# A change to a kernel

A Trainium2 kernel in Tile for eight cores. Each change is traced through the code before it is run; then its result is given, and at the end why.

## The inputs

From the reference program:

~~~python
D_MODEL = 1024
BATCH = 1
SEQ = 4096
DEPTH = 1
MIX_WIDTH = D_MODEL
GLA_HEADS = 4
GLA_WIDTH = MIX_WIDTH // 2
GLA_DV = GLA_WIDTH // GLA_HEADS
GLA_DK = GLA_DV // 2
GLA_QK = GLA_HEADS * GLA_DK
GLA_GATE_RANK = 16
GLA_GATE_NORM = 16.0
GDN_HEADS = 4
GDN_WIDTH = MIX_WIDTH - GLA_WIDTH
GDN_DK = GDN_WIDTH // GDN_HEADS
GDN_DV = GDN_DK
CONV_WIDTH = 4
CHUNK = 64
LN_EPS = 1e-5
RMS_EPS = 1e-6
ALPHA = (2.0 * DEPTH) ** 0.25
BETA_INIT = (8.0 * DEPTH) ** -0.25
IN_SIZES = (
    GLA_QK,
    GLA_QK,
    GLA_WIDTH,
    GLA_GATE_RANK,
    GLA_WIDTH,
    3 * GDN_WIDTH,
    GDN_HEADS,
    GDN_HEADS,
    GDN_WIDTH,
)
IN_COLS = sum(IN_SIZES)
kernel_name = 'hymba_gla_gdn_deepnorm_adaln'
_first_inputs = setup_float32
_narrow_inputs = setup_float32
~~~

The reference program's inputs, by name, type and shape, before any split over the cores:

~~~text
x: bfloat16 [1, 4096, 1024]
c: bfloat16 [1, 1024]
w_ada: bfloat16 [1, 1024, 3072]
b_ada: bfloat16 [1, 3072]
w_in: bfloat16 [1, 1024, 3608]
gla_w_gate_up: bfloat16 [1, 16, 256]
gla_b_gate: bfloat16 [1, 256]
gla_norm_w: bfloat16 [1, 128]
gdn_conv_w: bfloat16 [1, 4, 1536]
gdn_a_log: bfloat16 [1, 4]
gdn_dt_bias: bfloat16 [1, 4]
gdn_norm_w: bfloat16 [1, 128]
w_out: bfloat16 [1, 1024, 1024]
ln_w: bfloat16 [1, 1024]
ln_b: bfloat16 [1, 1024]
~~~

## The kernel

This version passes the check below. Parts that the changes do not touch are left out, as marked.

~~~python
import numpy as np
import ml_dtypes
from concourse import bass, mybir
from concourse.libnrt import PhysicalAddress, get_dma_mask_from_physical, logical_to_physical_core_id
from concourse.kernels.custom_comms.mesh import tile_mesh_allgather_device, tile_mesh_alltoall_device
BF = mybir.dt.bfloat16
F32 = mybir.dt.float32
AF = mybir.ActivationFunctionType
OP = mybir.AluOpType
GROUPS = [list(range(8))]
ALPHA = 2.0 ** 0.25
MESH = ("core_a", "core_b", "hbm")
LEVELS = (2, 4, 8, 16, 32, 64)
def input_shard_spec():
    return {"w_ada": (None, None, MESH), "b_ada": (None, MESH)}
def _const_table():
    r = np.arange(128)
    p, f = r[:, None], r[None, :]
    eye = (p == f).astype(np.float32)
    cols = [
        ("I", eye),
        ("TRI", (p <= f).astype(np.float32)),
# ... lines 23 to 41 left out
def kernel(tc, ins, outs):
# ... lines 43 to 53 left out
    with es:
# ... lines 55 to 59 left out
        drp = es.enter_context(tc.tile_pool(name="drp", bufs=1, space=bass.MemoryType.DRAM))
        psB = es.enter_context(tc.psum_pool(name="psB", bufs=3))
        psC = es.enter_context(tc.psum_pool(name="psC", bufs=2))
        cnt = [0]
        def pa(shape=(128, 512), dt=F32):
            cnt[0] += 1
            return psA.tile(list(shape), dt, name=f"pa{cnt[0]}", tag="mm")
        def pb(shape=(128, 512), dt=F32):
            cnt[0] += 1
            return psB.tile(list(shape), dt, name=f"pb{cnt[0]}", tag="mx")
        def pc_(shape=(128, 512), dt=F32):
            cnt[0] += 1
            return psC.tile(list(shape), dt, name=f"pc{cnt[0]}", tag="mc")
        mm = nc.tensor.matmul
        act = nc.scalar.activation
        V = nc.vector
        G = nc.gpsimd
        I32 = mybir.dt.int32
        def bc(ap2, n):
            return ap2.unsqueeze(1).broadcast_to([128, n, ap2.shape[1]])
        def sb(x):
            return x.unsqueeze(2).broadcast_to([128, 4, 128])
        tiny = cpool.tile([128, 128], BF, name="tiny")
        V.memset(tiny[:], 0.0)
        ct = cpool.tile([128, table.shape[1]], BF, name="ct")
        nc.sync.dma_start(out=tiny[0:8, :], in_=ins["c"][0, :].rearrange("(k p) -> k p", p=128))
        nc.scalar.dma_start(out=ct[:, 0:128], in_=table_d[:, 0:128])
        nc.scalar.dma_start(out=tiny[8:11, :], in_=ins["b_ada"][0, :].rearrange("(t p) -> t p", p=128))
        nc.scalar.dma_start(out=tiny[12:60, :], in_=ins["gdn_conv_w"][0].rearrange("j (c p) -> j c p", p=128))
        wada = hp.tile([128, 8, 384], BF, name="wada", tag="scr")
        nc.sync.dma_start(out=wada[:, 0:4], in_=ins["w_ada"][0, 0:512].rearrange("(k p) n -> p k n", p=128))
        nc.sync.dma_start(out=wada[:, 4:8], in_=ins["w_ada"][0, 512:1024].rearrange("(k p) n -> p k n", p=128))
        nw = cpool.tile([128, 2], BF, name="nw")
        def C(n):
            o, w = offs[n]
            return ct[:, o : o + w]
        I = C("I")
        halo = hp.tile([128, 1024], BF, name="halo", tag="attT0")
        G.memset(halo[:], 0.0)
        xs = []
        def load_x(h):
            xt = cpool.tile([128, 2, 1024], BF, name=f"xt{h}")
            xs.append(xt)
            base = pid_sp * 256 + h * 2048
            nc.sync.dma_start(
                out=xt[:], in_=ins["x"][0, bass.ds(base, 256), :].rearrange("(t p) n -> p t n", p=128)
            )
        flag = cpool.tile([128, 1], F32, name="flag")
        for h in range(2):
            hb = (pid_gp * 256 + (h * 2048 + 4093)) % 4096
            G.dma_start(out=halo[4 * h + 1 : 4 * h + 4, :], in_=ins["x"][0, bass.ds(hb, 3), :])
        G.dma_start(out=flag[:], in_=flags_d[bass.ds(pid_gp, 1), :, :].rearrange("a p o -> p (a o)"))
        load_x(0)
        win = ins["w_in"][0].rearrange("(k p) n -> p k n", p=128)
        def wload(name, a, n):
            t = wpool.tile([128, 8, n], BF, name=name, tag=name)
            nc.sync.dma_start(out=t[:], in_=win[:, :, a : a + n])
            return t
        w_k = wload("w_k", 2064, 512)
        nc.sync.dma_start(out=ct[:, 128:], in_=table_d[:, 128:])
        wsm = wpool.tile([128, 8, 128], BF, name="wsm")
# ... lines 121 to 123 left out
        gup = wpool.tile([128, 256], BF, name="gup")
        V.memset(gup[:], 0.0)
        nc.scalar.dma_start(out=gup[0:16, :], in_=ins["gla_w_gate_up"][0])
        nc.scalar.dma_start(out=gup[64:65, :], in_=ins["gla_b_gate"][0:1, :])
        hd = cpool.tile([128, 8], BF, name="hd")
        nc.scalar.dma_start(out=hd[:, 0:4], in_=ins["gdn_a_log"][0, :].partition_broadcast(128))
        nc.scalar.dma_start(out=hd[:, 4:8], in_=ins["gdn_dt_bias"][0, :].partition_broadcast(128))
        w_q = wload("w_q", 1552, 512)
        w_vv = wload("w_vv", 2576, 512)
# ... lines 133 to 135 left out
        load_x(1)
        nc.scalar.dma_start(out=nw[:, 0:1], in_=ins["gla_norm_w"][0, :].unsqueeze(1))
        nc.scalar.dma_start(out=nw[:, 1:2], in_=ins["gdn_norm_w"][0, :].unsqueeze(1))
        w_og = wpool.tile([128, 2, 8, 512], BF, name="w_og", tag="w_og")
        nc.sync.dma_start(out=w_og[:, 0], in_=win[:, :, 1040:1552])
        nc.sync.dma_start(out=w_og[:, 1], in_=win[:, :, 3096:3608])
        wo = wpool.tile([128, 8, 1024], BF, name="wout")
        nc.sync.dma_start(out=wo[:], in_=ins["w_out"][0].rearrange("(k p) n -> p k n", p=128))
        ptn = pb((128, 128), BF)
        nc.tensor.transpose(out=ptn[:], in_=tiny[:], identity=I)
        tinyT = cpool.tile([128, 64], F32, name="tinyT")
        V.tensor_copy(out=tinyT[:], in_=ptn[:, 0:64])
        c_sb = cpool.tile([128, 8], BF, name="c_sb")
        V.tensor_copy(out=c_sb[:], in_=ptn[:, 0:8])
        convf = tinyT[:, 12:60].rearrange("p (j c) -> p j c", j=4)
        pm = pb()
        for t in range(3):
            for k in range(8):
                mm(pm[:, t : t + 1], lhsT=wada[:, k, t * 128 : (t + 1) * 128], rhs=c_sb[:, k : k + 1],
                   start=(k == 0), stop=(k == 7))
        mod_m = cpool.tile([128, 3], F32, name="mod_m")
        V.tensor_tensor(out=mod_m[:], in0=pm[:, 0:3], in1=tinyT[:, 8:11], op=OP.add)
        mod = cpool.tile([128, 8, 3], F32, name="mod")
        tile_mesh_allgather_device(tc, mod[:], mod_m[:], "R p f -> S p R f", replica_groups=GROUPS)
        dg = wpool.tile([128, 12, 4, 128], BF, name="dg", tag="dg")
        def diag(cs):
            for c in cs:
                for j in range(4):
                    V.tensor_scalar(out=dg[:, c, j, :], in0=I, scalar1=convf[:, j, c : c + 1], scalar2=None, op0=OP.mult)
        nwh = cpool.tile([128, 2], F32, name="nwh")
        V.tensor_scalar(out=nwh[:], in0=nw[:], scalar1=0.5, scalar2=None, op0=OP.mult)
        n1 = {}
        for s in LEVELS[:-1]:
            n1[s] = wpool.tile([128, 8, 128], BF, name=f"n1_{s}")
            G.tensor_copy(out=n1[s][:], in_=bc(I, 8))
        n1[64] = wpool.tile([128, 8, 64], BF, name="n1_64")
        sbd = wpool.tile([128, 2, 2, 2, 128], BF, name="sbd")
        G.memset(sbd[:], 0.0)
        qbd = wpool.tile([128, 2, 2, 256], BF, name="qbd")
        G.memset(qbd[:], 0.0)
        nexpa = cpool.tile([128, 4], F32, name="nexpa")
        act(nexpa[:], hd[:, 0:4], AF.Exp)
        V.tensor_scalar(out=nexpa[:], in0=nexpa[:], scalar1=-1.0, scalar2=None, op0=OP.mult)
        modf = mod[:].rearrange("p r t -> p (r t)")
        sc1 = cpool.tile([128, 8], F32, name="sc1")
        V.tensor_scalar(out=sc1[:], in0=modf[:, 8:16], scalar1=1.0, scalar2=None, op0=OP.add)
        shf = modf[:, 0:8]
        def scale_wout():
            gcol = cpool.tile([128, 8], BF, name="gcol")
            V.tensor_scalar(out=gcol[:], in0=modf[:, 16:24], scalar1=1.0, scalar2=1.0 / ALPHA, op0=OP.add, op1=OP.mult)
            grep_ = hp.tile([128, 1024], BF, name="grep", tag="sil0")
            for n in range(2):
                pg = pc_()
                for q in range(4):
                    mm(pg[:, q * 128 : (q + 1) * 128], lhsT=gcol[:, n * 4 + q : n * 4 + q + 1].broadcast_to([128, 128]),
                       rhs=I, start=True, stop=True)
                act(grep_[:, n * 512 : (n + 1) * 512], pg[:], AF.Copy)
                yield
            for k in range(8):
                V.tensor_tensor(out=wo[:, k, :], in0=wo[:, k, :], in1=grep_[:], op=OP.mult)
                yield
        mhalf = hp.tile([128, 1], F32, name="mhalf")
        G.memset(mhalf[:], -0.5)
        def rsqrt(dst, x, shape):
            G.tensor_tensor(out=dst, in0=x, in1=mhalf[:, 0:1].broadcast_to([128] + list(shape)) if len(shape) == 1 else mhalf[:, 0:1].unsqueeze(1).broadcast_to([128] + list(shape)), op=OP.pow)
        st = [dict(), dict()]
        hTs = [hp.tile([128, 8, 260], BF, name=f"hT{h}") for h in range(2)]
        qkvT = hp.tile([128, 12, 256], BF, name="qkvT")
        glaqk = hp.tile([128, 2, 2, 256], BF, name="glaqk")
        def h_transpose(h):
            xt, hT = xs[h], hTs[h]
            for t in range(2):
# ... lines 208 to 210 left out
                for k in range(8):
                    o = hT[:, k, 4 + t * 128 : 4 + (t + 1) * 128]
                    if t == 0:
                        V.tensor_scalar(out=o, in0=px[:, k, :], scalar1=sc1[:, k : k + 1], scalar2=shf[:, k : k + 1],
                                        op0=OP.mult, op1=OP.add)
                    else:
                        act(o, px[:, k, :], AF.Identity, bias=shf[:, k : k + 1], scale=sc1[:, k : k + 1])
                yield
            if h == 0:
# ... lines 220 to 222 left out
                hh = cpool.tile([128, 8, 8], F32, name="hh")
                V.tensor_tensor(out=hh[:], in0=ph[:], in1=sc1[:].unsqueeze(2).broadcast_to([128, 8, 8]), op=OP.mult)
                V.tensor_tensor(out=hh[:], in0=hh[:], in1=shf.unsqueeze(2).broadcast_to([128, 8, 8]), op=OP.add)
                st[0]["h_last"] = V.tensor_scalar(out=hT[:, :, 0:4], in0=hh[:, :, 0:4], scalar1=flag[:], scalar2=None,
                                                  op0=OP.mult)
                V.tensor_copy(out=hTs[1][:, :, 0:4], in_=hh[:, :, 4:8])
                yield
        def qkv_part(h, order):
            hT = hTs[h]
            pend = []
            def conv(c, r0, r1):
                pc = pa((128, 2, 256))
                for e, r in ((0, r0), (1, r1)):
                    for j in range(4):
                        mm(pc[:, e, :], lhsT=dg[:, c + e, j, :], rhs=r[:, 1 + j : 257 + j],
                           start=(j == 0), stop=(j == 3))
                th = dp.tile([128, 2, 256], BF, name=f"th{h}_{c}", tag="th")
                act(th[:], pc[:], AF.Tanh, scale=0.5)
                V.scalar_tensor_tensor(out=qkvT[:, c : c + 2, :], in0=th[:], scalar=1.0, in1=pc[:],
                                       op0=OP.add, op1=OP.mult)
                if c < 8:
                    sq = hp.tile([128, 2, 256], BF, name=f"sq{h}_{c}", tag=f"sq{c}")
                    G.tensor_tensor(out=sq[:], in0=qkvT[:, c : c + 2, :], in1=qkvT[:, c : c + 2, :], op=OP.mult)
                    st[h][f"sq{c}"] = sq
            for c in order:
                raws = []
                for e in range(2):
# ... lines 250 to 254 left out
                    raw = dp.tile([128, 260], BF, name=f"raw{h}_{c + e}", tag=f"raw{e}")
                    act(raw[:], pr[:], AF.Copy)
                    raws.append(raw)
                    yield
# ... lines 259 to 264 left out
        def gqk(h):
            S, hT = st[h], hTs[h]
            for i, o in ((1, 256), (0, 0)):
                pt = pa((128, 2, 256))
                for g in range(2):
                    for k in range(8):
                        mm(pt[:, g, :], lhsT=w_gqk[:, k, o + g * 128 : o + (g + 1) * 128], rhs=hT[:, k, 4:260],
                           start=(k == 0), stop=(k == 7))
                    if g == 0:
                        yield
                act(glaqk[:, i], pt[:], AF.Copy)
                yield
        def vproj(h):
            S, hT = st[h], hTs[h]
            if h == 0:
                vt = hp.tile([128, 2, 512], BF, name="vt0")[:]
            else:
                dgl = wpool.tile([128, 12, 4, 128], BF, name="dgl", tag="dg")[:].rearrange("p a b c -> p (a b c)")
# ... lines 283 to 285 left out
            for t in range(2):
                pv = pa()
                for k in range(8):
                    mm(pv[:], lhsT=hT[:, k, 4 + t * 128 : 4 + (t + 1) * 128], rhs=w_v[:, k, :], start=(k == 0), stop=(k == 7))
                    if k == 3:
                        yield
                act(vt[:, t, :], pv[:], AF.Copy)
                yield
        def ogproj(h):
            S, hT = st[h], hTs[h]
            if h == 0:
                sil = hp.tile([128, 2, 2, 512], BF, name="sil0", tag="sil0")[:]
            else:
                sil = late["ln"][:, 0:4, :].rearrange("p (a b) n -> p a b n", a=2)
            S["sil"] = sil
            for t in range(2):
                for e in range(2):
# ... lines 303 to 308 left out
                    th = dp.tile([128, 512], BF, name=f"tg{h}_{e}_{t}", tag="th")
# ... lines 310 to 312 left out
        def small_gates(h):
            S, hT = st[h], hTs[h]
            ps = pa()
            for k in range(8):
                mm(ps[:, 0:256], lhsT=wsm[:, k, :], rhs=hT[:, k, 4:260], start=(k == 0), stop=(k == 7))
            smT = hp.tile([128, 256], BF, name=f"smT{h}", tag="smT")
            act(smT[:], ps[:, 0:256], AF.Identity, bias=C("E64"))
            yield
            pab = pc_((128, 2, 8))
            for t in range(2):
                mm(pab[:, t, :], lhsT=smT[:, t * 128 : (t + 1) * 128], rhs=I[:, 32:40], start=True, stop=True)
            pz = pc_((128, 2, 256))
            for g in range(2):
                mm(pz[:, g, :], lhsT=gup[:, g * 128 : (g + 1) * 128], rhs=smT[:], start=True, stop=True)
            scr = hp.tile([128, 6160], BF, name=f"scr{h}", tag="scr")
            pos = [0]
            def carve(shape, dt):
                n = int(np.prod(shape)) * (2 if dt == F32 else 1)
                ap = scr[:, pos[0] : pos[0] + n]
                pos[0] += n
                assert pos[0] <= 6160
                if dt == F32:
                    ap = ap.bitcast(F32)
                if len(shape) > 1:
                    names = "abcd"[: len(shape)]
                    ap = ap.rearrange("p (" + " ".join(names) + ") -> p " + " ".join(names),
                                      **{k: v for k, v in zip(names, shape)})
                return ap
# ... lines 341 to 347 left out
            GT = carve([2, 4, 128], BF)
            S["GT"] = GT
            S["az"] = scr[:, 0:512].rearrange("p (a b c) -> p a b c", a=2, b=2)
            xa = dp.tile([128, 2, 4], F32, name=f"xa{h}", tag="xa")
            V.tensor_tensor(out=xa[:], in0=pab[:, :, 0:4], in1=bc(hd[:, 4:8], 2), op=OP.add)
            tb = dp.tile([128, 2, 4], F32, name=f"tb{h}", tag="tb")
            act(tb[:], pab[:, :, 4:8], AF.Tanh, scale=0.5)
# ... lines 355 to 359 left out
            sp = dp.tile([128, 8], F32, name=f"sp{h}", tag="sp")
            V.scalar_tensor_tensor(out=sp[:], in0=xa[:].rearrange("p t h -> p (t h)"), scalar=0.0, in1=az[:, 512:520],
                                   op0=OP.max, op1=OP.add)
            gb = dp.tile([128, 2, 4], BF, name=f"gb{h}", tag="gb")
            V.tensor_tensor(out=gb[:], in0=sp[:].rearrange("p (t h) -> p t h", t=2), in1=bc(nexpa[:], 2), op=OP.mult)
            gf = gb[:].rearrange("p t h -> p (t h)")
            gf32 = dp.tile([128, 8], F32, name=f"gf32{h}", tag="gf32")
# ... lines 367 to 369 left out
            be = dp.tile([128, 2, 4], F32, name=f"be{h}", tag="be")
# ... lines 371 to 378 left out
            yield
            pd = pc_((128, 3, 8))
            for i, m in enumerate(("TRI", "ONES", "SU")):
                mm(pd[:, i, :], lhsT=C(m), rhs=gf, start=True, stop=True)
            ed = dp.tile([128, 3, 2, 4], F32, name=f"ed{h}", tag="ed")
# ... lines 384 to 386 left out
            for t in range(2):
                pD = pc_((128, 4, 128))
                mm(pD[:], lhsT=I, rhs=bc(C("NEGL"), 4), start=True, stop=False)
                for hh in range(4):
                    mm(pD[:, hh, :], lhsT=GT[:, t, hh, :], rhs=C("SU"), start=False, stop=(hh == 3))
                L = hp.tile([128, 4, 128], BF, name=f"L{h}{t}", tag=f"L{t}")
# ... lines 393 to 395 left out
            for t in range(2):
                pT = pc_((128, 4, 128))
                mm(pT[:], lhsT=I, rhs=bc(C("NEGT"), 4), start=True, stop=False)
                mm(pT[:], lhsT=C("SU"), rhs=GT[:, t], start=False, stop=True)
                LT = hp.tile([128, 4, 128], BF, name=f"LT{h}{t}", tag=f"LT{t}")
                act(LT[:], pT[:], AF.Exp)
                S["LT"].append(LT)
                pE = pc_((128, 4, 128))
                mm(pE[:], lhsT=C("ONES"), rhs=GT[:, t], start=True, stop=True)
                Et = hp.tile([128, 4, 128], BF, name=f"E{h}{t}", tag=f"E{t}")
# ... lines 406 to 412 left out
            def fl(t):
                return t.rearrange("p g t -> p (g t)")
# ... lines 415 to 418 left out
            dec = hp.tile([128, 2, 2], F32, name=f"dec{h}", tag=f"dec{h}")
# ... lines 420 to 422 left out
        def gla_local(h):
            S = st[h]
# ... lines 425 to 430 left out
            if h == 0:
                attT = hp.tile([128, 1024], BF, name="attT0", tag="attT0")[:].rearrange("p (a b c) -> p a b c", a=2, b=4)
                qb = hp.tile([128, 2, 256], BF, name="qb0")[:]
                upd = hp.tile([128, 2, 2, 128], BF, name="upd0")[:]
            else:
                sl1 = S["slot1"]
                attT = sl1[:, 2048:3072].rearrange("p (a b c) -> p a b c", a=2, b=4)
# ... lines 438 to 444 left out
            for t in range(2):
                ts = slice(t * 128, (t + 1) * 128)
                pt = pc_((128, 4, 128))
                for g in range(2):
                    mm(pt[:, 2 * g : 2 * g + 2, :], lhsT=kp[:, g, ts], rhs=qbd[:, g, :, ts], start=True, stop=True)
                V.tensor_tensor(out=attT[:, t], in0=pt[:], in1=bc(C("TRI"), 4), op=OP.mult)
            yield
            pkt = pc_((128, 2, 2, 128), BF)
            for t in range(2):
                for g in range(2):
                    nc.tensor.transpose(out=pkt[:, t, g, :], in_=kd[:, g, t * 128 : (t + 1) * 128], identity=I)
            kdT = S["az"]
            act(kdT, pkt[:], AF.Copy)
            yield
            for t in range(2):
                pu = pc_((128, 2, 256))
                for g in range(2):
                    mm(pu[:, g, :], lhsT=kdT[:, t, g, :], rhs=vt[:, t, g * 256 : (g + 1) * 256], start=True, stop=True)
                act(upd[0:64, t], pu[0:64, :, 0:128], AF.Copy)
                act(upd[64:128, t], pu[64:128, :, 128:256], AF.Copy)
            yield
            dec = S["dec"]
            EX = hp.tile([128, 8, 228], BF, name=f"EX{h}", tag="EX")
            S["EX"] = EX
            dd = dp.tile([128, 2], F32, name=f"dd{h}", tag="dd")
# ... lines 470 to 479 left out
        GX = hp.tile([128, 2, 8, 128], BF, name="GX")
        Z = hp.tile([128, 8, 128], BF, name="Z")[:]
        mix0 = hp.tile([128, 8192], BF, name="mix0", tag="mix0")
        RHS = mix0[:, 0:2048].rearrange("p (a b c) -> p a b c", a=2, b=4)
        qE = hp.tile([128, 2, 4, 128], BF, name="qE")
        GA, X = GX[:, 0], GX[:, 1]
        def split(tl, s, par):
            return tl.rearrange("p q (b e s) -> p q b e s", e=2, s=s)[:, :, :, par, :]
        def slots(h):
            S = st[h]
            S["slot0"] = wpool.tile([128, 8, 512], BF, name="slot0", tag="w_q")[:].rearrange("p a b -> p (a b)")
            S["slot1"] = wpool.tile([128, 8, 512], BF, name="slot1", tag="w_k")[:].rearrange("p a b -> p (a b)")
        def gdn_local(h):
            S = st[h]
            ed, be = S["ed"], S["be"]
            if h == 0:
                KQ = mix0[:, 2048:4096].rearrange("p (a b c) -> p a b c", a=2, b=4)
                UW = mix0[:, 4096:6144].rearrange("p (a b c) -> p a b c", a=2, b=4)
                MTQ = mix0[:, 6144:8192].rearrange("p (a b c) -> p a b c", a=2, b=4)
            else:
                sl0, sl1 = S["slot0"], S["slot1"]
                KQ = sl0[:, 0:2048].rearrange("p (a b c) -> p a b c", a=2, b=4)
                UW = sl0[:, 2048:4096].rearrange("p (a b c) -> p a b c", a=2, b=4)
                MTQ = sl1[:, 0:2048].rearrange("p (a b c) -> p a b c", a=2, b=4)
            if h == 0:
                BM = hp.tile([128, 4, 256], BF, name="BM0")[:]
            else:
                BM = S["dgl"][:, 1024:2048].rearrange("p (a b) -> p a b", a=4)
            B0, M0 = BM[:, :, 0:128], BM[:, :, 128:256]
            MT, QpT = MTQ[:, :, :, 0:128], MTQ[:, :, :, 128:256]
            S["KQ"], S["UW"], S["MT"], S["QpT"], S["B0"] = KQ, UW, MT, QpT, B0
            pss = pb((128, 2, 8))
            for c in (4, 6):
                for e in range(2):
# ... lines 514 to 516 left out
            ssk = dp.tile([128, 2, 4], F32, name=f"ssk{h}", tag="ssk")
            V.tensor_scalar(out=ssk[:], in0=pss[:, :, 4:8], scalar1=4e-6, scalar2=None, op0=OP.add)
            rk2 = dp.tile([128, 2, 4], F32, name=f"rk2{h}", tag="rk2")
            V.reciprocal(out=rk2[:], in_=ssk[:])
            brk2 = dp.tile([128, 2, 4], F32, name=f"brk2{h}", tag="brk2")
            V.tensor_tensor(out=brk2[:], in0=be[:], in1=rk2[:], op=OP.mult)
            nb = dp.tile([128, 2, 4], F32, name=f"nb{h}", tag="nb")
            V.tensor_scalar(out=nb[:], in0=brk2[:], scalar1=-1.0, scalar2=None, op0=OP.mult)
            for t in range(2):
                ts = slice(t * 128, (t + 1) * 128)
                pA = pb((128, 4, 128))
                for hh in range(4):
                    mm(pA[:, hh, :], lhsT=qkvT[:, 4 + hh, ts], rhs=qkvT[:, 4 + hh, ts], start=True, stop=True)
                L = S["L"][t]
                for hh in range(4):
                    V.scalar_tensor_tensor(out=L[:, hh, :], in0=pA[:, hh, :], scalar=nb[:, t, hh : hh + 1], in1=L[:, hh, :],
                                           op0=OP.mult, op1=OP.mult)
                V.tensor_tensor(out=GA[:, 4 * t : 4 * t + 4, :], in0=L[:], in1=bc(I, 4), op=OP.add)
                G.tensor_tensor(out=X[:, 4 * t : 4 * t + 4, :], in0=GA[:, 4 * t : 4 * t + 4, :], in1=bc(C("X1M"), 4), op=OP.mult)
                yield
            c2 = dp.tile([128, 2, 4], F32, name=f"c2{h}", tag="c2")
# ... lines 538 to 541 left out
            for t in range(2):
                pz1 = pb((128, 4, 128), BF)
                for p in range(4):
                    nc.tensor.transpose(out=pz1[:, p, :], in_=GA[:, 4 * t + p, :], identity=I)
                V.tensor_tensor(out=Z[:, 4 * t : 4 * t + 4, :], in0=pz1[:], in1=bc(C("Z1M"), 4), op=OP.mult)
                yield
            def side():
                for t in range(2):
                    ts = slice(t * 128, (t + 1) * 128)
                    pk = pb((128, 4, 128), BF)
                    for c in range(4):
                        nc.tensor.transpose(out=pk[:, c, :], in_=qkvT[:, 4 + c, ts], identity=I)
                    V.tensor_tensor(out=RHS[:, t, :, 128:256], in0=pk[:], in1=sb(c2[:, t, :]), op=OP.mult)
                    for hh in range(4):
                        act(KQ[:, t, hh, 0:128], pk[:, hh, :], AF.Copy, scale=ed[:, 2, t, hh : hh + 1])
                    yield
                for t in range(2):
                    ts = slice(t * 128, (t + 1) * 128)
                    pQ = pb((128, 4, 128))
                    for hh in range(4):
                        mm(pQ[:, hh, :], lhsT=qkvT[:, 4 + hh, ts], rhs=qkvT[:, hh, ts], start=True, stop=True)
                    V.tensor_tensor(out=KQ[:, t, :, 128:256], in0=pQ[:], in1=S["LT"][t][:], op=OP.mult)
                    G.tensor_tensor(out=qE[:, t], in0=qkvT[:, 0:4, ts], in1=S["E"][t][:], op=OP.mult)
                    yield
                pss = pb((128, 2, 4))
                for c in (0, 2):
                    for e in range(2):
# ... lines 569 to 571 left out
                epsq = hp.tile([128, 2, 4], F32, name=f"epsq{h}")
                V.tensor_scalar(out=epsq[:], in0=pss[:], scalar1=4e-6, scalar2=1e-6 * 128, op0=OP.add, op1=OP.mult)
                S["epsq"] = epsq
                rk = dp.tile([128, 2, 4], F32, name=f"rk{h}", tag="rk")
                rsqrt(rk[:], ssk[:], (2, 4))
                c1 = dp.tile([128, 2, 4], F32, name=f"c1{h}", tag="c1")
                V.scalar_tensor_tensor(out=c1[:], in0=be[:], scalar=0.5, in1=rk[:], op0=OP.mult, op1=OP.mult)
                yield
                for t in range(2):
                    ts = slice(t * 128, (t + 1) * 128)
                    pv = pb((128, 4, 128), BF)
                    for c in range(4):
                        nc.tensor.transpose(out=pv[:, c, :], in_=qkvT[:, 8 + c, ts], identity=I)
# ... lines 585 to 587 left out
            for s in LEVELS:
# ... lines 589 to 591 left out
                def odd(q0, q1):
                    return n1[s][:, q0:q1, :].unsqueeze(2) if last else split(n1[s][:], s, 1)[:, q0:q1]
                for t in range(2):
                    p1 = pb((128, 4, 64))
                    for p in range(4):
                        mm(p1[:, p, :], lhsT=GA[:, 4 * t + p, :], rhs=split(Z, s, 1)[:, 4 * t + p], start=True, stop=True)
                    V.tensor_tensor(out=odd(4 * t, 4 * t + 4), in0=p1[:].rearrange("p q (b s) -> p q b s", s=s), in1=lm, op=OP.mult)
                yield
                next(sd, None)
                for t in range(2):
                    p3 = pb((128, 4, 64))
                    for p in range(4):
                        q = 4 * t + p
                        mm(p3[:, p, :], lhsT=X[:, q, :], rhs=odd(q, q + 1)[:, 0], start=True, stop=True)
                    act(split(Z, s, 1)[:, 4 * t : 4 * t + 4], p3[:].rearrange("p q (b s) -> p q b s", s=s), AF.Copy)
                    if not last:
                        p2 = pb((128, 4, 64))
                        for p in range(4):
                            q = 4 * t + p
                            mm(p2[:, p, :], lhsT=n1[s][:, q, :], rhs=split(X, s, 0)[:, q], start=True, stop=True)
                        act(split(X, s, 0)[:, 4 * t : 4 * t + 4], p2[:].rearrange("p q (b s) -> p q b s", s=s), AF.Copy)
                yield
                next(sd, None)
            for _ in sd:
                pass
            for t in range(2):
                for q in range(2):
                    pu = pb((128, 2, 256))
                    for e in range(2):
                        hh = 2 * q + e
                        mm(pu[:, e, :], lhsT=Z[:, 4 * t + hh, :], rhs=RHS[:, t, hh, :], start=True, stop=True)
                    act(UW[:, t, 2 * q : 2 * q + 2, :], pu[:], AF.Copy)
                yield
            def evac(q, o, i):
                if q == 0:
                    act(o, i, AF.Copy)
                else:
                    V.tensor_copy(out=o, in_=i)
            for q in range(2):
                pbm = pb((128, 2, 256))
                for e in range(2):
                    hh = 2 * q + e
                    mm(pbm[:, e, :], lhsT=KQ[:, 0, hh, 0:128], rhs=UW[:, 0, hh, :], start=True, stop=False)
                    mm(pbm[:, e, 128:256], lhsT=I, rhs=S["L"][0][:, hh, :], start=False, stop=True)
                evac(q, BM[:, 2 * q : 2 * q + 2, :], pbm[:])
            yield
            for t in (1, 0):
                for q in range(2):
                    pmq = pb((128, 2, 256))
                    for e in range(2):
                        hh = 2 * q + e
                        mm(pmq[:, e, :], lhsT=UW[:, t, hh, 128:256], rhs=KQ[:, t, hh, :], start=True, stop=False)
                        mm(pmq[:, e, 0:128], lhsT=I, rhs=S["L"][t][:, hh, :], start=False, stop=False)
                        mm(pmq[:, e, 128:256], lhsT=I, rhs=qE[:, t, hh, :], start=False, stop=True)
                    evac(q, MTQ[:, t, 2 * q : 2 * q + 2, :], pmq[:])
                yield
            EX = S["EX"]
            for q in range(2):
                pc = pb((128, 2, 256))
                for e in range(2):
                    hh = 2 * q + e
                    mm(pc[:, e, 0:128], lhsT=MT[:, 1, hh, :], rhs=B0[:, hh, :], start=True, stop=False)
                    mm(pc[:, e, 0:128], lhsT=KQ[:, 1, hh, 0:128], rhs=UW[:, 1, hh, 0:128], start=False, stop=True)
                    S["g_last"] = mm(pc[:, e, 128:256], lhsT=M0[:, hh, :], rhs=MT[:, 1, hh, :], start=True, stop=True)
                ex = EX[:, 4 * q : 4 * q + 4, :].rearrange("p (e j) f -> p e j f", e=2)
                for e in range(2):
                    act(ex[:, e, :, 0:128], bc(pc[:, e, 128:256], 2), AF.Copy)
                V.tensor_copy(out=ex[:, :, :, 128:192], in_=pc[:, :, 0:128].rearrange("p e (j c) -> p e j c", j=2))
            yield
        def exchange(h):
            S = st[h]
            EV = hp.tile([128, 8, 228], BF, name=f"EV{h}", tag="EV")
            S["EV"] = EV
            tile_mesh_alltoall_device(tc, EV[:], S["EX"][:], "R p S f -> S p R f", replica_groups=GROUPS)
        ST = [hp.tile([128, 9, 96], BF, name=f"ST{h}") for h in range(2)]
        V.memset(ST[0][:, 0, :], 0.0)
        def chain(h):
            S = st[h]
            EV, T = S["EV"], ST[h]
            if h == 1:
                V.tensor_copy(out=T[:, 0, :], in_=ST[0][:, 8, :])
            dcol = hp.tile([128, 8], F32, name=f"dc{h}", tag="dcol")
            V.tensor_copy(out=dcol[:], in_=EV[:, :, 224])
            for c in range(8):
                if c == 7:
                    back(h)
                    if h == 1:
                        break
                pS = pb((128, 64))
                mm(pS[:], lhsT=EV[:, c, 0:128], rhs=T[:, c, 0:64], start=True, stop=True)
                V.tensor_tensor(out=T[:, c + 1, 0:64], in0=pS[:], in1=EV[:, c, 128:192], op=OP.add)
                V.scalar_tensor_tensor(out=T[:, c + 1, 64:96], in0=T[:, c, 64:96], scalar=dcol[:, c : c + 1],
                                       in1=EV[:, c, 192:224], op0=OP.mult, op1=OP.add)
                yield
        def back(h):
            S = st[h]
            BK = hp.tile([128, 8, 96], BF, name=f"BK{h}", tag="BK")
            S["BK"] = BK
            tile_mesh_alltoall_device(tc, BK[:], ST[h][:, 0:8, :], "R p S f -> S p R f", replica_groups=GROUPS)
        def states(h):
            S = st[h]
            BK = S["BK"]
            S["S0"] = [BK[:, 2 * hh : 2 * hh + 2, 0:64] for hh in range(4)]
            S1 = hp.tile([128, 2, 256], BF, name=f"S1{h}", tag="sq4")[:].rearrange("p a b -> p (a b)").rearrange("p (a b) -> p a b", a=4)
            S["S1"] = [S1[:, hh, :] for hh in range(4)]
            p1 = (pc_, pb)[h]((128, 4, 128))
            for hh in range(4):
                mm(p1[:, hh, :], lhsT=S["MT"][:, 0, hh, :], rhs=S["S0"][hh], start=True, stop=True)
            V.tensor_tensor(out=S1, in0=p1[:], in1=S["B0"], op=OP.add)
            for g2 in range(2):
                sl = slice(64 * g2, 64 * g2 + 64)
                bk = BK[sl, :, 64:96].rearrange("p (g i) f -> p g i f", g=2)
                act(sbd[sl, 0, :, g2, :].rearrange("p g (i f) -> p g i f", i=4), bk, AF.Copy)
                for g in range(2):
                    V.scalar_tensor_tensor(out=sbd[sl, 1, g, g2, :].rearrange("p (i f) -> p i f", i=4), in0=bk[:, g],
                                           scalar=S["dec"][sl, 0, g : g + 1],
                                           in1=S["upd"][sl, 0, g, :].rearrange("p (i f) -> p i f", i=4),
                                           op0=OP.mult, op1=OP.add)
        def osc_tile(h, t):
            if (h, t) == (1, 0):
                return st[1]["dgl"][:, 2048:6144]
            tag = "w_vv" if (h, t) == (0, 1) else "w_gqk"
            return wpool.tile([128, 8, 512], BF, name=f"osc{h}{t}", tag=tag)[:].rearrange("p a b -> p (a b)")
        def out_tile(h, t):
            S = st[h]
            osc = osc_tile(h, t)
            px, pz_ = ((pc_, pa), (pb, pb), (pc_, pc_), (pa, pa))[2 * h + t]
            ss = dp.tile([128, 8], F32, name=f"ss{h}{t}", tag="ss")
            rs = dp.tile([128, 8], F32, name=f"rs{h}{t}", tag="rs")
            junk = dp.tile([128, 128], BF, name=f"jk{h}{t}", tag="junk")
            y = osc[:, 0:1024].rearrange("p (a b) -> p a b", a=8)
            pd = px((128, 4, 128))
            for hh in range(4):
                mm(pd[:, hh, :], lhsT=S["KQ"][:, t, hh, 128:256], rhs=S["UW"][:, t, hh, 0:128], start=True, stop=False)
                mm(pd[:, hh, :], lhsT=S["QpT"][:, t, hh, :], rhs=S[f"S{t}"][hh], start=False, stop=True)
            pg = px((128, 4, 128))
            for g in range(2):
                mm(pg[:, 2 * g : 2 * g + 2, :], lhsT=S["qb"][:, g, t * 128 : (t + 1) * 128], rhs=sbd[:, t, g, :, :],
                   start=True, stop=False)
                for e in range(2):
                    hh = 2 * g + e
                    mm(pg[:, hh, :], lhsT=S["attT"][:, t, hh, :], rhs=S["vt"][:, t, hh * 128 : (hh + 1) * 128],
                       start=False, stop=(e == 1))
            for src, o in ((pd, 4), (pg, 0)):
                for hh in range(4):
                    act(junk[:], src[:, hh, :], AF.Square, accum_out=ss[:, o + hh : o + hh + 1])
                r4 = rs[:, o : o + 4]
                if o:
                    V.scalar_tensor_tensor(out=r4, in0=ss[:, 4:8], scalar=2.0 / 256, in1=S["epsq"][:, t, :],
                                           op0=OP.mult, op1=OP.add)
                else:
                    V.tensor_scalar(out=r4, in0=ss[:, 0:4], scalar1=2.0 / 256, scalar2=64e-6, op0=OP.mult, op1=OP.add)
                rsqrt(r4, r4, (4,))
            yield
            for src, o in ((pd, 4), (pg, 0)):
                for hh in range(4):
                    V.scalar_tensor_tensor(out=y[:, o + hh, :], in0=src[:, hh, :], scalar=rs[:, o + hh : o + hh + 1],
                                           in1=S["sil"][:, t, o // 4, hh * 128 : (hh + 1) * 128],
                                           op0=OP.mult, op1=OP.mult)
            yield
            py = (pc_, pb)[h]((128, 8, 128), BF)
            for i in (4, 5, 6, 7, 0, 1, 2, 3):
                nc.tensor.transpose(out=py[:, i, :], in_=y[:, i, :], identity=I)
            yT = osc[:, 1024:2048].rearrange("p (a b) -> p a b", a=8)
            for i in (1, 0):
                act(yT[:, 4 * i : 4 * i + 4, :], py[:, 4 * i : 4 * i + 4, :], AF.Copy, scale=nwh[:, i : i + 1])
            yield
            st6 = dp.tile([128, 2, 6], F32, name=f"st6{h}{t}", tag="st6")
            pzs = []
            for n in range(2):
                pz = pz_()
                pzs.append(pz)
                mm(pz[:], lhsT=I, rhs=xs[h][:, t, n * 512 : (n + 1) * 512], start=True, stop=False)
                for i, k in enumerate((4, 5, 6, 7, 0, 1, 2, 3)):
                    mm(pz[:], lhsT=yT[:, k, :], rhs=wo[:, k, n * 512 : (n + 1) * 512], start=False, stop=(i == 7))
                    if i in (1, 3, 5):
                        yield
                if n == 0:
                    V.bn_stats(out=st6[:, n, :], in_=pz[:])
                yield
            V.bn_stats(out=st6[:, 1, :], in_=pzs[1][:])
            mv = dp.tile([128, 2], F32, name=f"mv{h}{t}", tag="mv")
            V.bn_aggr(out=mv[:], in_=st6[:].rearrange("p a b -> p (a b)"))
            rstd = dp.tile([128, 1], F32, name=f"rstd{h}{t}", tag="rstd")
            V.tensor_scalar(out=mv[:, 1:2], in0=mv[:, 1:2], scalar1=1e-5 / (ALPHA * ALPHA), scalar2=None, op0=OP.add)
            rsqrt(rstd[:], mv[:, 1:2], (1,))
            nmu = dp.tile([128, 1], F32, name=f"nmu{h}{t}", tag="nmu")
            V.scalar_tensor_tensor(out=nmu[:], in0=mv[:, 0:1], scalar=-1.0, in1=rstd[:], op0=OP.mult, op1=OP.mult)
            yield
            zn = osc[:, 2048:3072]
            ob = osc[:, 3072:4096]
            act(zn[:, 0:512], pzs[0][:], AF.Identity, bias=nmu[:], scale=rstd[:])
            if (h, t) == (1, 1):
                V.tensor_scalar(out=zn[:, 512:1024], in0=pzs[1][:], scalar1=rstd[:], scalar2=nmu[:], op0=OP.mult, op1=OP.add)
            else:
                act(zn[:, 512:1024], pzs[1][:], AF.Identity, bias=nmu[:], scale=rstd[:])
            V.tensor_tensor(out=ob, in0=zn, in1=late["w"], op=OP.mult)
            V.tensor_tensor(out=ob, in0=ob, in1=late["b"], op=OP.add)
            send_out(h, t, ob)
            yield
        POOL, SP = mybir.EngineType.Pool, mybir.EngineType.SP
        def send_out(h, t, ob):
            rows = out[0, h * 2048 : (h + 1) * 2048, :].rearrange("(s t p) n -> t s p n", s=8, t=2, p=128)[t]
            dram = (h, t) == (0, 1)
            if dram:
                recv = drp.tile([8, 128, 1024], BF, name=f"evo{h}{t}")
                slot = lambda r: recv[r]
            else:
                if t == 1:
                    recv = wpool.tile([128, 8192], BF, name="recv1", tag="w_og")
                else:
                    recv = hp.tile([128, 8192], BF, name=f"recv0{h}", tag="mix0")
                slot = lambda r: recv[:, r * 1024 : (r + 1) * 1024]
            with tc.collective(replica_groups=GROUPS, shared_outs=[recv[:]], sems=2, stream=f"out{h}{t}") as cc:
                for arm in tc.SwitchCoreId([POOL, SP], n=128):
                    rank = arm.logical % 8
                    phys = [logical_to_physical_core_id(arm.logical - rank + r) for r in range(8)]
                    if rank == 0:
                        nc.sync.dma_start(out=rows[0], in_=ob)
                        cc.wait_entry_barrier(synchronizes=[recv[:]])
                        for sem, lo, hi in ((cc.sems[0], 1, 4), (cc.sems[1], 4, 8)):
                            inc = sum(bin(get_dma_mask_from_physical(phys[r], phys[0])).count("1") for r in range(lo, hi))
                            part = recv[lo:hi] if dram else recv[:, lo * 1024 : hi * 1024]
                            cc.wait_inc(sem, inc, acquire=[part])
                            if dram:
                                for r in range(lo, hi):
                                    nc.sync.dma_start(out=rows[r], in_=slot(r))
                            else:
                                nc.sync.dma_start(out=rows[lo:hi].rearrange("s p n -> p s n"),
                                                  in_=part.rearrange("p (s n) -> p s n", s=hi - lo))
                    else:
                        pa_ = PhysicalAddress.from_phys(phys[0])
                        cc.remote_dma(slot(rank), ob, remote_sem=cc.sems[0 if rank < 4 else 1], pid=pa_.pnc, routing_id=pa_.rid,
                                      dma_engine_mask=get_dma_mask_from_physical(phys[rank], phys[0]))
        late = {}
        def late_loads():
            tl = wpool.tile([128, 8, 512], BF, name="late", tag="w_v")
            late["ln"] = tl
            late["w"] = tl[:, 4:6, :].rearrange("p a b -> p (a b)")
            late["b"] = tl[:, 6:8, :].rearrange("p a b -> p (a b)")
            nc.sync.dma_start(out=late["w"], in_=ins["ln_w"][0, :].partition_broadcast(128))
            nc.sync.dma_start(out=late["b"], in_=ins["ln_b"][0, :].partition_broadcast(128))
            yield
        def run(level, gen):
            with tc.high_priority(offset=tc.cur_priority - level * 4000):
                for _ in gen:
                    pass
        def chainit(*gens):
            for g in gens:
                yield from g
        def alternate(*gens):
            live = list(gens)
            while live:
                for g in list(live):
                    if next(g, "end") == "end":
                        live.remove(g)
                    else:
                        yield
        def once(fn, *args):
            fn(*args)
            yield
        run(1, once(diag, (4, 5, 6, 7)))
        run(1, h_transpose(0))
        run(2, small_gates(0))
        run(5, scale_wout())
        run(2, qkv_part(0, (4, 6)))
        with tc.issue_after(st[0]["h_last"].ins):
            run(3, once(diag, (0, 1, 2, 3)))
            run(4, once(diag, (8, 9, 10, 11)))
        run(4, qkv_part(0, (0, 2, 8, 10)))
        run(6, h_transpose(1))
        run(5, gqk(0))
        run(5, vproj(0))
        run(5, gla_local(0))
        run(3, gdn_local(0))
        run(3, once(exchange, 0))
        run(6, small_gates(1))
        run(6, qkv_part(1, (4, 6)))
        run(7, qkv_part(1, (0, 2)))
        run(3, chain(0))
        run(7, gqk(1))
        run(7, qkv_part(1, (8, 10)))
        run(8, vproj(1))
        slots(1)
        run(4, gla_local(1))
        run(3, gdn_local(1))
        run(3, once(exchange, 1))
        run(10, late_loads())
        og0, og1 = ogproj(0), ogproj(1)
        tl = [out_tile(h, t) for h in range(2) for t in range(2)]
        def pull(gen, n):
            for _ in range(n):
                if next(gen, "end") == "end":
                    break
        E = mybir.EngineType
        def steps(seq):
            for step in seq.split():
                if step == "ST":
                    states(1)
                elif step[0] == "o":
                    pull(og1, int(step[1:]))
                else:
                    pull(tl[int(step[1])], int(step[2:] or 1))
        with tc.manual_schedule(engines={E.PE}):
            pull(og0, 16)
            states(0)
            steps("F0 o4 Y0 F1 o4 Y1")
            for i, _ in enumerate(chain(1)):
                steps(("o1", "o1", "T0", "A0", "A0", "A0", "A0", "")[i])
        with tc.manual_schedule(engines={E.PE, E.DVE, E.Activation, E.Pool}):
            steps("B0 B0 B0 B0 S0 T1 Z0 A1 A1 A1 A1 ST o2 F2 B1 B1 B1 B1 S1 Y2 Z1 F3 o4 T2 Y3 "
                  "A2 A2 A2 A2 T3 B2 B2 B2 B2 S2 A3 A3 A3 A3 Z2 B3 B3 B3 B3 S3 Z3")
~~~

## The check

Each version is built for the chip and then run in the instruction-level simulator with its race detector on. The run must end, and the outputs must be finite and agree with the reference within bounds. A version can fail by a data race, a semaphore race, a deadlock, NaN or inf, wrong values, a read of memory that it has not written, or a refusal by the build. The simulator fills memory that was never written with NaN and refuses most reads of bytes that still belong to an earlier tile. Tile gives a tile its slot at its first write; tiles of one tag take their slots in the order in which the code first writes them, while other ready work may be reordered; a deadlock over slots is found when the kernel is built.

## Change 1, to the kernel above

~~~diff
--- before.py
+++ after.py
@@ -655,8 +655,8 @@
                     S["g_last"] = mm(pc[:, e, 128:256], lhsT=M0[:, hh, :], rhs=MT[:, 1, hh, :], start=True, stop=True)
                 ex = EX[:, 4 * q : 4 * q + 4, :].rearrange("p (e j) f -> p e j f", e=2)
                 for e in range(2):
-                    act(ex[:, e, :, 0:128], bc(pc[:, e, 128:256], 2), AF.Copy)
-                V.tensor_copy(out=ex[:, :, :, 128:192], in_=pc[:, :, 0:128].rearrange("p e (j c) -> p e j c", j=2))
+                    S["ex_act"] = act(ex[:, e, :, 0:128], bc(pc[:, e, 128:256], 2), AF.Copy)
+                S["ex_dve"] = V.tensor_copy(out=ex[:, :, :, 128:192], in_=pc[:, :, 0:128].rearrange("p e (j c) -> p e j c", j=2))
             yield
         def exchange(h):
             S = st[h]
@@ -748,8 +748,9 @@
                     V.scalar_tensor_tensor(out=y[:, o + hh, :], in0=src[:, hh, :], scalar=rs[:, o + hh : o + hh + 1],
                                            in1=S["sil"][:, t, o // 4, hh * 128 : (hh + 1) * 128],
                                            op0=OP.mult, op1=OP.mult)
-            yield
-            py = (pc_, pb)[h]((128, 8, 128), BF)
+                    if hh % 2:
+                        yield
+            py = (pc_ if h + t == 0 else pb)((128, 8, 128), BF)
             for i in (4, 5, 6, 7, 0, 1, 2, 3):
                 nc.tensor.transpose(out=py[:, i, :], in_=y[:, i, :], identity=I)
             yT = osc[:, 1024:2048].rearrange("p (a b) -> p a b", a=8)
@@ -895,9 +896,11 @@
         with tc.manual_schedule(engines={E.PE}):
             pull(og0, 16)
             states(0)
-            steps("F0 o4 Y0 F1 o4 Y1")
+        with tc.manual_schedule(engines={E.PE, E.DVE, E.Activation, E.Pool}):
+            with tc.issue_after(st[1]["ex_act"].ins), tc.issue_after(st[1]["ex_dve"].ins):
+                steps("F0")
+            steps("o4 Y0 Y0 o2")
             for i, _ in enumerate(chain(1)):
-                steps(("o1", "o1", "T0", "A0", "A0", "A0", "A0", "")[i])
-        with tc.manual_schedule(engines={E.PE, E.DVE, E.Activation, E.Pool}):
-            steps("B0 B0 B0 B0 S0 T1 Z0 A1 A1 A1 A1 ST o2 F2 B1 B1 B1 B1 S1 Y2 Z1 F3 o4 T2 Y3 "
-                  "A2 A2 A2 A2 T3 B2 B2 B2 B2 S2 A3 A3 A3 A3 Z2 B3 B3 B3 B3 S3 Z3")
+                steps(("Y0 o1", "Y0 o1", "o1", "o1", "T0", "A0", "A0", "")[i])
+            steps("F1 A0 A0 B0 B0 B0 B0 ST Y1 Y1 S0 Y1 Y1 o4 Z0 F2 T1 A1 A1 A1 A1 o2 Y2 Y2 Y2 Y2 F3 B1 B1 B1 B1 S1 T2 Z1 "
+                  "Y3 Y3 Y3 Y3 A2 A2 A2 A2 T3 B2 B2 B2 B2 S2 A3 A3 A3 A3 Z2 B3 B3 B3 B3 S3 Z3")
~~~

### Trace

1. The diff by hunks.
 - `gdn_local`: stores `S["ex_act"]` and `S["ex_dve"]`, the instructions returned by the last EX copies. Data movement is unchanged.
 - `out_tile`, Y part: the single yield becomes `if hh % 2: yield`, four yields over `pd` and `pg`.
 - `out_tile`, `py`: tile (0,1) moves from tag "mc" to "mx"; (0,0) stays in "mc", and both h=1 tiles stay in "mx".
 - Final schedule: F0 and everything after it, `chain(1)` and `back(1)` included, go under manual order on PE, DVE, Activation and Pool. F1 moves behind `back(1)`. F0 sits inside two `issue_after` blocks.

2. Do the names exist when read? `gdn_local(1)` has run to its end before the schedule, and its `S` is `st[1]`, so both keys are set. `.ins` on a returned instruction is already how `st[0]["h_last"].ins` is used, there on a `tensor_scalar`; `act` and `tensor_copy` are builders of the same kind. Each edge points back to an earlier instruction on its own engine, and nothing in `gdn_local(1)` reads what F0 writes, so no cycle forms.

3. Do the pulls match the yields? One tile needs F, 4 Y, T, 4 A, 4 B, S, Z: 16.
 - Tile 0: F0, Y0 Y0, Y0 at i=0 and i=1, T0 at i=4, A0 at i=5 and 6, then A0 A0, four B0, S0, Z0.
 - Tile 1: F1, Y1 Y1, Y1 Y1, T1, four A1, four B1, S1, Z1.
 - Tiles 2 and 3: F, four Y, T, four A, four B, S, Z each.
 `chain(1)` yields for c=0..6, so i runs 0..6; the eighth resume calls `back(1)` and breaks. All 16 phases of every tile run, and no letter is off by one.

4. The og1 pulls. Before: 4+4+1+1+2+4 = 16. After: 4+2+1+1+1+1+4+2 = 16. The body of `ogproj` is partly left out, so its yield positions are unseen. All 16 pulls now precede the first Y2, which reads `S["sil"]` for h=1, and therefore Y3 as well. The reads of `sil` are supplied no later than before.

5. Tag "mc" (`bufs=2`). `states(0)` takes p1, read at once by its `tensor_tensor`. F0 takes pd0 and pg0: two live. Their last readers are the fourth Y0, at i=1. T0 at i=4 then takes py0, read inside T0. F2 takes pd2, pg2 after that; four Y2 end them. A2 and B2 take the two pz tiles. At no allocation is an older tile still awaiting a later reader.

6. Tag "mx" (`bufs=3`). Each `pS` of the chain is read directly by its DVE add, with pd0 and pg0 elsewhere. F1 takes pd1 and pg1. Does ST overflow, since Y1 has not yet run? `states(1)` uses `(pc_, pb)[1]`, so p1 is the third of three slots, and its reader is in the same function. Four Y1 free pd1 and pg1. T1 takes py1 and reads it; A1 and B1 hold pz twice; T2 takes py2 as the third, after S1 but before Z1. T3 comes after Z1. The peak is three.

7. Tag "mm". The psA line is left out; psB and psC hold five of eight banks, so psA can be at most three. Old peak: a half-built og tile plus both pz of tile 0, then pd3, pg3 and an og tile, so three were needed whenever og1 takes pa in quarters. New: after i=3 ten og pulls are done, so og tile 3 is half built while A0 and B0 hold two pz. `o4` finishes og tile 3 and begins og tile 4 while Z0 still has to read both pz: 2+1 again, provided tile 3's readers are in its own pulls. The 16 pulls of `og0` complete `sil0` before Y0, which fits that. F3 takes pd3 and pg3 only after Z0 and the last `o2`. The count does not rise.

8. Does moving F1 behind `back(1)` expose overwritten data? `BK1` shares tag "BK" with `BK0`. F1 has t=1 and reads `S["S1"]`, not `S0`; the BK0 readers are `states(0)` and F0, both earlier than `back(1)`. The release of BK0 does not wait on F1.

9. `sbd` is one buffer, rewritten by `states(1)`, and F1 reads `sbd[:, 1]`. The sequence has F1 before ST, so the rewrite is a tracked write after read. The same holds for the "sq4" slot: S1 of h=0 is last read in F1, S1 of h=1 first written in ST. Swapping those two would have been the fault here.

10. "mix0": KQ, UW and QpT of h=0 are read by F1. `recv00` takes that slot in Z0, after F1. `recv01` follows in Z2, `recv1` in "w_og" at Z3, after the last og matmul. `osc11` reuses "w_gqk" with its first write in Y3, after Z0's send of `osc00`.

11. Small dp tiles, whose `bufs` line is unseen: `rs` lives F to the last Y. F1 follows the last Y0, F2 the last Y1, F3 the last Y2, so one is live. `st6` runs from the end of A to S: S0 precedes A1, S1 precedes A2, S2 precedes A3. `rstd` and `nmu` run S to Z: S0/Z0, S1/Z1, S2/Z2, S3/Z3 never overlap. One slot would do.

12. Can the extra manual engines stall cores against each other? `back(1)` now has its Pool part in order, and each core runs the same sequence: F0 and chain first, then the exchange, then F1. Nothing the exchange needs comes later on any core. Z0's collective follows ST, hence follows `back(1)` everywhere. `send_out` already ran under Pool manual order; F0 contains no collective for `issue_after` to hold.

13. Are split Y reads a PSUM conflict? DVE reads of pg0 may run near PE work in another bank; two live tiles never share a bank. The Trainium skill's PSUM page makes same-bank access by two engines an error, and the tracked slot releases keep a successor out until the last Y0 reader completes. The BF16 `py` of [128, 8, 128] is 2048 bytes, one bank, in "mx" as in "mc".

14. Weighing: no certain or possible fault was found. The riskiest new access is F1's read of `sbd[:, 1]` and S1 after `back(1)`; the order `F1 ... ST` closes it. Remaining doubt lies in nested `issue_after` and in a collective's Pool instructions under manual order. The forecast is that the version passes.

Verdict before the run: it passes the check (chance of passing: 82 in 100).

### Result

The version passed the check.

## Why change 1 passed

A near version deadlocked:

~~~text
concourse.bass_interp.DeadlockException: Deadlock detected!
Tile pc234_2607 (needed by I-2608, InstMatmult from kernel.py::755) is waiting for a slot of tag 'mc' of pool 'psC' (bufs=2); all of that tag's slots are held by pc232_2579, pc233_2588.
If the tiles on a line above must be live at the same time, raise bufs= for their tag or give some of them another tag.
Core 0, ins I-2609, InstMatmult from kernel.py::755 deadlocked waiting for instruction I-2608, InstMatmult from kernel.py::755 to start in instruction I-2609
Core 0, ins I-2610, InstMatmult from kernel.py::755 deadlocked waiting for instruction I-2609, InstMatmult from kernel.py::755 to start in instruction I-2610
[cut]
~~~

From that version to this one:

~~~diff
--- before.py
+++ after.py
@@ -751,5 +751,5 @@
                     if hh % 2:
                         yield
-            py = (pc_, pb)[h]((128, 8, 128), BF)
+            py = (pc_ if h + t == 0 else pb)((128, 8, 128), BF)
             for i in (4, 5, 6, 7, 0, 1, 2, 3):
                 nc.tensor.transpose(out=py[:, i, :], in_=y[:, i, :], identity=I)
~~~

The weak place is `py` of tile (0,1), since the new order puts `F2` before `T1`: `Z0 F2 T1 A1 A1 A1 A1 o2 Y2 Y2 Y2 Y2`. Tile 2 draws `pd` and `pg` from `pc_`, so from `F2` until the second `Y2`, which holds the last read of `pd`, both slots of tag "mc" (`bufs=2`) are held; `pg` keeps its slot until the fourth. `T1` falls inside that span.

With `py = (pc_, pb)[h]` tile 1 has h=0 and asks for a third "mc" slot. The near run says so: pc234 is "needed by I-2608, InstMatmult from kernel.py::755", the transpose into `py`, while "all of that tag's slots are held by pc232_2579, pc233_2588". The shared counter makes 232, 233 and 234 the `pd` and `pg` of `F2` and the `py` of `T1`: in the near version only `T0` and `T1` draw `py` from "mc", no tile is drawn between `F2` and `T1`, and `pS` tiles of the chain are drawn between `F0` and `T0`. The `Y2` reads that would free them come after `T1` and `A1` in the manual order: on DVE they stand behind the `bn_stats` of `A1`, which needs matmuls that stand behind the transposes of `T1` on PE.

The new line `py = (pc_ if h + t == 0 else pb)` sends that tile to "mx" (`bufs=3`). There `pd` and `pg` of tile 1 had their last reads by the fourth `Y1`, and the `p1` of `states(1)` is read inside `ST`, so a slot comes free. The deciding rule, that a tile waits until a slot of its tag is released, comes from the message. The kernel before the change kept `py` in "mc" safely because its string ran `T1` before `F2`.

On a chip. No chip run of this version is shown, and a pass in the simulator leaves that open.

The trace in hindsight. Steps 5 and 6 decide it together: step 6 counts `py1` in "mx" with a peak of three, and step 5's list of "mc" tiles no longer contains it. Neither says that `T1` now lies between `F2` and `Y2`, where "mc" is full, and step 14 names F1's read of `sbd[:, 1]` as the riskiest access instead. The forecast holds, but two sentences of step 5 are false as written. `pd0` is last read in the second `Y0`, and only `pg0` in the fourth. An older tile does await a later reader at some allocations, as `pd2` does when `pg2` is taken; what holds is that no more than two "mc" tiles are live at once.

Step 7 rests on the partly left-out `ogproj` and the left-out psA line, and step 11 does without the unseen dp `bufs`. The pass settles, for the build and the simulator, the doubts in step 14 over nested `issue_after` and the collective under Pool manual order. The swap named in step 9 was not run.

To carry over. When a manual schedule is reordered, recount each PSUM tag at every tile's first write: a tile must not be requested between the matmuls that fill all the tag's slots and the reads, later in the same order, that free them, if those reads stand on their own listed engine behind work that waits for that request.
